# A change to a kernel

A Trainium2 kernel in Tile for eight cores. Each change is traced through the code before it is run; then its result is given, and at the end why.

## The inputs

From the reference program:

~~~python
D_MODEL = 2048
BATCH = 1
SEQ = 512
DEPTH = 2
DIFF_HEADS = 8
DIFF_QK_DIM = 64
DIFF_V_DIM = 128
DIFF_WIDTH = DIFF_HEADS * DIFF_V_DIM
MLA_HEADS = 8
MLA_Q_RANK = 512
MLA_KV_RANK = 512
MLA_NOPE_DIM = 128
MLA_ROPE_DIM = 64
MLA_V_DIM = 128
MLA_WIDTH = MLA_HEADS * MLA_V_DIM
MIX_WIDTH = DIFF_WIDTH + MLA_WIDTH
IN_SIZES = (
    DIFF_HEADS * 2 * DIFF_QK_DIM,
    DIFF_HEADS * 2 * DIFF_QK_DIM,
    DIFF_WIDTH,
    DIFF_WIDTH,
    MLA_Q_RANK,
    MLA_KV_RANK,
    MLA_ROPE_DIM,
    MLA_WIDTH,
)
IN_WIDTH = sum(IN_SIZES)
ROPE_THETA = 10000.0
NUM_BUCKETS = 32
MAX_DISTANCE = 128
BLOCK_Q = 128
EPS = 1e-6
NEG_INF = -1e30
kernel_name = "hymba_diffattn_mla_hybrid"
_drawn_inputs = setup_float32
def setup_float32(seed: int = 0) -> dict:
    key = jax.random.key(0)
    ks = jax.random.split(key, 12)
    f32 = jnp.float32
    x = jax.random.normal(ks[0], (BATCH, SEQ, D_MODEL), f32)
    norm_g = 1.0 + 0.02 * jax.random.normal(ks[1], (DEPTH, D_MODEL), f32)
    w_in = jax.random.normal(ks[2], (DEPTH, D_MODEL, IN_WIDTH), f32) * D_MODEL ** -0.5
    diff_lambda = 0.1 * jax.random.normal(ks[3], (DEPTH, 4, DIFF_QK_DIM), f32)
    diff_subln_g = 1.0 + 0.02 * jax.random.normal(ks[4], (DEPTH, DIFF_V_DIM), f32)
    rel_bias_table = 0.2 * jax.random.normal(ks[5], (NUM_BUCKETS, DIFF_HEADS), f32)
    mla_q_norm_g = 1.0 + 0.02 * jax.random.normal(ks[6], (DEPTH, MLA_Q_RANK), f32)
    w_uq = jax.random.normal(ks[7], (DEPTH, MLA_Q_RANK, MLA_HEADS * (MLA_NOPE_DIM + MLA_ROPE_DIM)), f32) * MLA_Q_RANK ** -0.5
    mla_kv_norm_g = 1.0 + 0.02 * jax.random.normal(ks[8], (DEPTH, MLA_KV_RANK), f32)
    w_ukv = jax.random.normal(ks[9], (DEPTH, MLA_KV_RANK, MLA_HEADS * (MLA_NOPE_DIM + MLA_V_DIM)), f32) * MLA_KV_RANK ** -0.5
    w_out = jax.random.normal(ks[10], (DEPTH, MIX_WIDTH, D_MODEL), f32) * MIX_WIDTH ** -0.5
    final_norm_g = 1.0 + 0.02 * jax.random.normal(ks[11], (D_MODEL,), f32)
    return {"x": x, "norm_g": norm_g, "w_in": w_in, "diff_lambda": diff_lambda,
            "diff_subln_g": diff_subln_g, "rel_bias_table": rel_bias_table,
            "mla_q_norm_g": mla_q_norm_g, "w_uq": w_uq, "mla_kv_norm_g": mla_kv_norm_g,
            "w_ukv": w_ukv, "w_out": w_out, "final_norm_g": final_norm_g}
def setup_float32(seed=0):
    import zlib
    import numpy as np
    out = dict(_drawn_inputs(seed))
    spreads = {}
    factors = {'norm_g': 3.019,
     'diff_lambda': 3.331,
     'diff_subln_g': 6.796,
     'mla_q_norm_g': 8.0,
     'mla_kv_norm_g': 8.0,
     'final_norm_g': 2.905}
    for name, (base, spread) in spreads.items():
        noise = np.random.default_rng([zlib.crc32(name.encode()), seed]).standard_normal(out[name].shape)
        drawn = base * np.exp(spread * noise) if base else spread * noise
        out[name] = __import__('jax').numpy.asarray(drawn.astype(out[name].dtype))
    for name, factor in factors.items():
        out[name] = (out[name] * factor).astype(out[name].dtype)
    return out
def setup_inputs():
    return {k: jnp.asarray(v).astype(jnp.bfloat16) for k, v in setup_float32(0).items()}
~~~

## The kernel

This version passes the check below. Parts that the changes do not touch are left out, as marked.

~~~python
import math
import ml_dtypes
import numpy as np
import concourse.bass as bass
from concourse import mybir
from concourse.libnrt import PhysicalAddress, get_dma_mask_from_physical
from concourse.replica_groups import logical_to_physical_core_id
BF = mybir.dt.bfloat16
F16 = mybir.dt.float16
F32 = mybir.dt.float32
U32 = mybir.dt.uint32
F32R = mybir.dt.float32r
ACT = mybir.ActivationFunctionType
ALU = mybir.AluOpType
AX = mybir.AxisListType
D = 2048
S = 512
EPS = 1e-6
NEG = -1e30
HS = 2.0 ** -6
GROUPS = [list(range(8))]
BC = "R p f -> S p R f"
ROWS = "R p f -> S (R p) f"
def input_shard_spec():
    eight = ("core_a", "core_b", "hbm")
    return {"x": (None, None, eight), "rel_bias_table": (None, eight)}
def _bucket(d):
    n = np.maximum(d, 0)
    nf = np.maximum(n, 1).astype(np.float32)
    large = 16 + (np.log(nf / np.float32(16)) / np.float32(math.log(8.0)) * np.float32(16)).astype(np.int32)
    large = np.minimum(large, 31)
    return np.where(n < 16, n, large)
def _constants():
    pos = np.arange(S, dtype=np.float32)
    inv = (1.0 / (10000.0 ** (np.arange(0, 64, 2, dtype=np.float32) / np.float32(64)))).astype(np.float32)
    ang = pos[:, None] * inv[None, :]
    ang = np.concatenate([ang, ang], axis=-1)
    cos, sin = np.cos(ang).T, np.sin(ang).T
    sgn = np.where(np.arange(64) < 32, -1.0, 1.0)[:, None]
    rope = np.concatenate([cos, sin * sgn], 0).astype(np.float32)
    b = _bucket(511 - np.arange(640))
    p, m = np.arange(128)[:, None], np.arange(512)[None, :]
    tab = np.zeros((128, 1664), np.float32)
    tab[:, 0:128] = np.eye(128)
# ... lines 45 to 48 left out
    for col in range(639):
        tab[b[col] if col <= 511 else 32, 1024 + col] = 1.0
    return rope, tab.astype(ml_dtypes.bfloat16)
def to_first(cc, sem, t):
    for arm in cc.tc.SwitchCoreId([mybir.EngineType.Pool]):
# ... lines 54 to 58 left out
        if rank:
# ... lines 60 to 66 left out
            )
        else:
            cc.wait_inc(sem, sum(m.bit_count() for m in masks[1:]), acquire=[t])
def kernel(tc, ins, outs):
    nc = tc.nc
    rope_np, tab_np = _constants()
    c_rope = nc.inline_tensor(rope_np, name="ropetab")
    c_tab = nc.inline_tensor(tab_np, name="bftab")
    toep = nc.dram_tensor("toep", [128, 640], BF)
    out = outs[0]
    V, A, P, T, SY = nc.vector, nc.scalar, nc.gpsimd, nc.tensor, nc.sync
    pid = nc.sync.partition_id()
    pidp = nc.gpsimd.partition_id()
    pidt = nc.tensor.partition_id()
    pidv = nc.vector.partition_id()
    A.preload_act_table_set("natural_log_exp_and_others")
    with tc.sbuf_pool(name="c", bufs=1) as cp, tc.sbuf_pool(name="w", bufs=1) as wp, tc.sbuf_pool(
        name="b", bufs=1
    ) as bp, tc.sbuf_pool(name="t", bufs=2) as tp, tc.psum_pool(name="mm", bufs=5) as mmp, tc.psum_pool(
        name="o", bufs=2
    ) as op, tc.psum_pool(name="sm", bufs=1) as smp:
        def half():
            return op.tile([128, 256], F32, name="o", tag="o")
        ET = mybir.EngineType
        man = tc.manual_schedule(engines={ET.Pool, ET.SP, ET.PE, ET.DVE, ET.Activation})
        man.__enter__()
        def mm():
            return mmp.tile([128, 512], F32, name="mm", tag="mm")
        big = bp.tile([128, 8448], BF, name="big")
        xT = big[:, 0:8192].rearrange("p (r a t) -> p r a t", r=8, a=2)
        latb = bp.tile([128, 4096], F32R, name="latg")
        partt = [bp.tile([128, 512], F32R, name=f"parts{i}") for i in range(2)]
        krg = bp.tile([128, 8, 64], F16, name="krg")
        mag = [bp.tile([128, 8, 256], F16, name=f"mag{i}") for i in range(2)]
        mbg = [bp.tile([128, 8, 256], F16, name=f"mbg{i}") for i in range(2)]
        fin = [big[:, 2112 * i : 2112 * i + 2112].rearrange("p (r f) -> p r f", r=8) for i in range(4)]
        finw = [
            big[:, 2112 * i : 2112 * i + 2112].bitcast(F32).rearrange("p (r f) -> p r f", r=8) for i in range(4)
        ]
        fsum = [t[:, :, 128] for t in finw]
        shared = [big, latb, *partt, krg, *mag, *mbg]
        col = tc.collective(replica_groups=GROUPS, shared_outs=[t[:] for t in shared], sems=27)
        cc = col.__enter__()
        sems = list(cc.sems)
        def bcast(dst, src, pattern=BC):
            s = sems.pop(0)
            inc = cc.remote_dma_broadcast_einops(dst, src, remote_sem=s, repeat=pattern)
            cc.wait_inc(s, inc, acquire=[dst])
        xown = tp.tile([128, 4, 256], BF, name="xown", bufs=8, tag="x32")
        SY.dma_start(out=xown[:], in_=ins["x"][0, :, :].rearrange("(t p) c -> p t c", p=128))
        V.memset(big[:, 8192:8448], 0.0)
        eyet = cp.tile([128, 128], BF, name="eyet")
        A.dma_start(out=eyet[:], in_=c_tab[:, 0:128])
        eyeb = eyet[:]
        rows0 = cp.tile([16, 128], BF, name="rows0")
        A.dma_start(out=rows0[:], in_=ins["norm_g"][0, :].rearrange("(k p) -> k p", p=128))
        tcol = tp.tile([32, 1], BF, name="tcol", bufs=1)
        A.dma_start(out=tcol[:], in_=ins["rel_bias_table"][:, :])
        oneh = bp.tile([33, 640], BF, name="oneh", tag="rkb")
        A.dma_start(out=oneh[:], in_=c_tab[0:33, 1024:1664])
        seltab = cp.tile([32, 384], BF, name="seltab")
        A.dma_start(out=seltab[:], in_=c_tab[0:32, 128:512])
        rows = cp.tile([18, 128], BF, name="rows")
        rows1 = cp.tile([2, 128], BF, name="rows1")
        w = [dict(), dict()]
        win = [ins["w_in"][l, :, :].rearrange("(k p) n -> p k n", p=128) for l in range(2)]
        def ds(base):
            return bass.ds(pid * 128 + base, 128)
        def load(l, nm, after=None, eng=SY):
            def go(**kw):
                d = eng.dma_start(**kw)
                if after is not None:
                    tc.add_manual_dep(
                        d.ins,
                        after.ins.name,
                        mybir.DependencyInfo(mybir.DependencyClass.Sync, mybir.DependencyReason.DATA),
                        reason="leave the queue to the exchange in front",
                    )
            if nm == "wo":
                t = wp.tile([128, 16, 256], BF, name="wo")
                go(
                    out=t[:],
                    in_=ins["w_out"][l, :, bass.ds(pid * 256, 256)].rearrange("(k p) n -> p k n", p=128),
                )
            elif nm == "uq":
                t = wp.tile([128, 4, 256], BF, name="uq")
                go(
                    out=t[:, :, 0:192],
                    in_=ins["w_uq"][l, :, bass.ds(pid * 192, 192)].rearrange("(k p) n -> p k n", p=128),
                )
            elif nm == "ukv":
                t = wp.tile([128, 4, 256], BF, name="ukv")
                go(
                    out=t[:],
                    in_=ins["w_ukv"][l, :, bass.ds(pid * 256, 256)].rearrange("(k p) n -> p k n", p=128),
                )
            elif nm == "wkr":
                t = wp.tile([128, 16, 128], BF, name="wkr")
                go(out=t[:, :, 0:64], in_=win[l][:, :, 5120:5184])
            else:
                t = wp.tile([128, 16, 128], BF, name=nm)
                base = {"wl": 4096, "wq": 0, "wk": 1024, "wv": 2048, "wa": 3072, "wb": 5184}[nm]
                if nm == "wl":
                    tv = t[:].rearrange("p (r a) n -> p a r n", a=2)
                    wv = win[l][:, :, ds(base)].rearrange("p (r a) n -> p a r n", a=2)
                    for a in range(2):
                        go(out=tv[:, a], in_=wv[:, a])
                else:
                    go(out=t[:], in_=win[l][:, :, ds(base)])
            w[l][nm] = t
        mask = cp.tile([128, 512], BF, name="mask")
        load(0, "wl")
        xob = bp.tile([128, 2, 512], BF, name="xob")
        ones_f = cp.tile([128, 128], F32, name="ones_f")
        V.memset(ones_f[:], 1.0)
        ones_r = cp.tile([128, 128], F32R, name="ones_r")
        V.tensor_copy(ones_r[:], ones_f[:])
        xs = HS * HS / D
        sele_f = cp.tile([16, 256], F32, name="sele_f")
        V.memset(sele_f[:], 0.5 * 512.0 * EPS * xs)
        zf = tp.tile([128, 512], F32, name="zf", bufs=8, tag="x32")
        V.memset(zf[:], 0.0)
        for p0 in (32, 64):
            V.tensor_copy(partt[0][p0 : 2 * p0], zf[p0 : 2 * p0])
        bxe = cp.tile([128, 1], F32, name="bxe")
        V.memset(bxe[:], EPS * EPS * HS * HS)
        bx = cp.tile([128, 1], F32, name="bx")
        V.memset(bx[:], EPS * HS * HS)
        be = cp.tile([128, 1], F32, name="be")
        V.memset(be[:], EPS)
        sqs = []
        for a in range(2):
            tr = mmp.tile([128, 512], BF, name="trb", tag="mm")
            for t in range(4):
                T.transpose(tr[:, 128 * t : 128 * t + 128], xown[:, t, 128 * a : 128 * a + 128], eyeb)
            V.tensor_copy(xob[:, a, :], tr[:])
            bcast(xT[:, :, a, :], xob[:, a, :])
            sq = tp.tile([128, 512], F32R, name="sq", bufs=4)
            sq_i = A.activation(sq[:], tr[:], ACT.Square)
            sqs.append(sq[:])
        tb = tp.tile([33, 128], BF, name="tb", bufs=1)
        P.memset(tb[:], NEG)
        P.tensor_copy(tb[0:32, :], tcol[:].to_broadcast([32, 128]))
        P.dma_start(out=rows[0:8, :], in_=ins["mla_q_norm_g"][:, :].rearrange("l (k p) -> (l k) p", p=128))
        P.dma_start(out=rows[8:16, :], in_=ins["mla_kv_norm_g"][:, :].rearrange("l (k p) -> (l k) p", p=128))
        P.dma_start(out=rows[16:18, :], in_=ins["diff_subln_g"][:, :])
        P.dma_start(
            out=rows1[:], in_=ins["norm_g"][1, bass.ds(pidp * 256, 256)].rearrange("(k p) -> k p", p=128)
        )
        gps = mmp.tile([128, 512], BF, name="trb", tag="mm")
        T.transpose(gps[:, 0:16], rows0[:], eyeb[0:16, 0:16])
        g0s = cp.tile([128, 16], F32, name="g0s")
        V.tensor_scalar_mul(g0s[:], gps[:, 0:16], HS)
        def send_sq(pieces, dst, n=512):
            ss = smp.tile([128, 512], F32, name="ss", tag="sm")
            for i, sq in enumerate(pieces):
                T.matmul(ss[:, 0:n], lhsT=ones_r[:], rhs=sq, start=(i == 0), stop=(i == len(pieces) - 1))
            row = tp.tile([2, 512], F32R, name="row", bufs=2)
            copied = V.tensor_copy(row[:, 0:n], ss[0:2, 0:n])
            bcast(dst, row[:, 0:n], ROWS)
            return copied
        wl32 = wp.tile([128, 16, 128], F32R, name="wl32", tag="wc")
        def fold(a):
            V.tensor_tensor(
                wl32[:].rearrange("p (r a) n -> p a r n", a=2)[:, a],
                w[0]["wl"][:].rearrange("p (r a) n -> p a r n", a=2)[:, a],
                g0s[:].rearrange("p (r a) -> p a r", a=2)[:, a].unsqueeze(2).to_broadcast([128, 8, 128]),
                ALU.mult,
            )
        fold(0)
        row_i = send_sq(sqs, partt[0][0:16, :])
        fold(1)
        usb = bp.tile([128, 640], BF, name="usb", tag="rqb")
        for lo, hi in ((0, 512), (512, 640)):
            u = mm()
            T.matmul(u[:, 0 : hi - lo], lhsT=tb[:], rhs=oneh[0:33, lo:hi], start=True, stop=True)
            usb_i = A.activation(usb[:, lo:hi], u[:, 0 : hi - lo], ACT.Copy)
        SY.dma_start(out=toep[:, :], in_=usb[:])
        warm = mm()
        for i in range(6):
            T.matmul(warm[:], lhsT=eyeb, rhs=xown[:, 0:2, :].rearrange("p t c -> p (t c)"), start=True, stop=True)
        load(0, "wq", row_i)
        load(0, "wk", usb_i)
        load(0, "wkr", usb_i)
        strip = cp.tile([128, 512], BF, name="strip")
        SY.dma_start(
            out=strip[:],
            in_=toep[:, :].flatten()[127 : 127 + 128 * 639].rearrange("(p f) -> p f", f=639)[:, 0:512],
        )
        load(0, "wa", usb_i)
        rope = cp.tile([128, 512], F32, name="rope")
        SY.dma_start(out=rope[:], in_=c_rope[:, :])
        SY.dma_start(out=mask[:], in_=c_tab[:, 512:1024])
        lamt = bp.tile([128, 2, 2, 2, 64], BF, name="lamt", tag="vb")
        SY.dma_start(
            out=lamt[:].rearrange("p a b c d -> p (a b c d)"),
            in_=ins["diff_lambda"][:, :, :].rearrange("l a b -> (l a b)").partition_broadcast(128),
        )
        eye16 = cp.tile([128, 128], F16, name="eye16")
        P.tensor_copy(eye16[:], eyeb)
        eyer = cp.tile([128, 128], F32R, name="eyer")
        P.tensor_copy(eyer[:], eyeb)
        sel = cp.tile([128, 386], F32R, name="sel")
        P.tensor_copy(sel[0:32, 0:384], seltab[:])
        gf = cp.tile([128, 256], BF, name="gf")
        P.dma_start(out=gf[:], in_=ins["final_norm_g"][bass.ds(pidp * 256, 256)].partition_broadcast(128))
        P.tensor_copy(sel[0:16, 128:384], sele_f[:])
        for p0 in (32, 64):
# ... lines 275 to 277 left out
        for p0 in (32, 64):
            P.tensor_copy(partt[1][p0 : 2 * p0], zf[p0 : 2 * p0])
        def rstd_b(dst, part, lo, scale, bias, n=128):
            ps = mm()
            T.matmul(ps[:], lhsT=sel[0:n, lo : lo + 128], rhs=part[0:n, :], start=True, stop=True)
            ln = tp.tile([128, 512], F32, name="ln", bufs=2)
            A.activation(ln[:], ps[:], ACT.Ln, scale=scale, bias=bias[:])
            A.activation(dst[:], ln[:], ACT.Exp, scale=-0.5)
        def rstd_c(dst, part):
            ps = smp.tile([128, 512], F32, name="ss", tag="sm")
            for i in range(4):
                T.matmul(
                    ps[:, 2 * i : 2 * i + 2],
                    lhsT=part[:, 128 * i : 128 * i + 128],
                    rhs=sel[:, 384:386],
                    start=True,
                    stop=True,
                )
            pv = ps[:, 0:8].rearrange("p (a b) -> p b a", b=2)
            ln = tp.tile([128, 2, 4], F32, name="lnc")
            A.activation(ln[:, 0], pv[:, 0], ACT.Ln, scale=xs, bias=bx[:])
            A.activation(ln[:, 1], pv[:, 1], ACT.Ln, scale=1.0 / 512, bias=bxe[:])
            A.activation(dst[:], ln[:], ACT.Exp, scale=-0.5)
        lat0 = mm()
        xh = xT.bitcast(F16)
        order0 = [(r, a) for a in range(2) for r in range(8)]
        for a in range(2):
            for r in range(8):
                x32 = tp.tile([128, 512], F32R, name="x32", bufs=8, tag="x32")
                if r % 2 or r == 6:
                    V.tensor_copy(x32[:], xT[:, r, a, :])
                else:
                    A.activation(x32[:], xT[:, r, a, :], ACT.Copy)
                T.matmul(
                    lat0[:], lhsT=wl32[:, 2 * r + a, :], rhs=x32[:], start=(a + r == 0), stop=(a == 1 and r == 7)
                )
        for r in range(8):
            V.tensor_scalar_mul(xh[:, r, 0, :], xT[:, r, 0, :], g0s[:, 2 * r : 2 * r + 1])
        gps2 = mmp.tile([128, 512], BF, name="trb", tag="mm")
        T.transpose(gps2[:, 0:18], rows[:], eyeb[0:18, 0:18])
        gc = cp.tile([128, 18], F32, name="gc")
        V.tensor_copy(
            gc[:, 0:16].rearrange("p (l s k) -> p l s k", l=2, s=2),
            gps2[:, 0:16].rearrange("p (s l k) -> p l s k", l=2, s=2),
        )
        V.tensor_copy(gc[:, 16:18], gps2[:, 16:18])
        g1s = cp.tile([128, 2], F32, name="g1s")
        gsub, glat = [], []
        for l in range(2):
            t = cp.tile([128, 1], F32, name=f"glat{l}")
            V.tensor_copy(t[:], gc[:, 8 * l : 8 + 8 * l][:, bass.ds(pidv, 1)])
            glat.append(t)
        for r in range(8):
            dst, src, g = xh[:, r, 1, :], xT[:, r, 1, :], g0s[:, 2 * r + 1 : 2 * r + 2]
            if r % 3 == 0:
                A.activation(dst, src, ACT.Copy, scale=g)
            else:
                V.tensor_scalar_mul(dst, src, g)
        man.__exit__(None, None, None)
        man = tc.manual_schedule(engines={ET.Pool, ET.SP, ET.PE})
        man.__enter__()
        for l in range(2):
            t = cp.tile([128, 1], F32, name=f"gsub{l}")
            V.tensor_scalar_mul(t[:], gc[:, 16 + l : 17 + l], 1.0 - (0.8 - 0.6 * math.exp(-0.3 * l)))
            gsub.append(t)
        def h(k):
            return xh[:, k // 2, k % 2, :]
        ks = [2 * r + a for r, a in order0]
        xres = bp.tile([128, 2, 512], F32R, name="xres")
        for l in range(2):
            L0 = l == 0
            W = w[l]
            def proj(dst, wt, c0=0, n=512):
                for i, k in enumerate(ks):
                    last = T.matmul(
                        dst[:, c0 : c0 + n], lhsT=wt[:, k, :], rhs=h(k)[:, c0 : c0 + n], start=(i == 0), stop=(i == 15)
                    )
                return last
            rsb = bp.tile([128, 512], F32, name="rsb")
            qp = mm()
            if L0:
                lat = lat0
            else:
                lat = mm()
                proj(lat, W["wl"], 0, 256)
                send_last()
                proj(qp, W["wq"], 0, 256)
                proj(lat, W["wl"], 256, 256)
            if 1:
                latg = latb[:, 0:2048].bitcast(F16).rearrange("p (r t) -> p r t", r=8)
            lats = bp.tile([128, 512], F16, name="lats")
            A.activation(lats[:], lat[:], ACT.Copy, scale=glat[l][:])
            bcast(latg, lats[:])
            sq = tp.tile([128, 512], F32R, name="sq", bufs=4)
            A.activation(sq[:], lat[:], ACT.Square)
            rstd_b(rsb, partt[l], 0, xs, bx, 16)
            if L0:
                proj(qp, W["wq"])
            else:
                proj(qp, W["wq"], 256, 256)
            row_i = send_sq([sq[:]], partt[l][16:32, :])
            P.tensor_copy(W["wkr"][:, :, 64:96], W["wkr"][:, :, 32:64])
            P.tensor_copy(W["wkr"][:, :, 96:128], W["wkr"][:, :, 0:32])
            for nm in ("uq", "ukv", "wb") if L0 else ("uq", "ukv"):
                load(l, nm, row_i)
            qT = bp.tile([128, 512], F16, name="qT")
            V.scalar_tensor_tensor(qT[:], qp[:], 0.125, rsb[:], ALU.mult, ALU.mult)
            kp = mm()
            proj(kp, W["wk"])
            kT = bp.tile([128, 512], F16, name="kT")
            V.tensor_tensor(kT[:], kp[:], rsb[:], ALU.mult)
            if L0:
                pr = bp.tile([128, 4, 64], F32, name="lpr", tag="mbT")
                lv = lamt[:].rearrange("p l a b d -> p (l a) b d")
                tc.keep_in_program_order(V.tensor_tensor(pr[:], lv[:, :, 0, :], lv[:, :, 1, :], ALU.mult))
                lsm = cp.tile([128, 4], F32, name="lsm")
                V.tensor_reduce(lsm[:], pr[:], axis=AX.X, op=ALU.add)
                lex = cp.tile([128, 4], F32, name="lex")
                A.activation(lex[:], lsm[:], ACT.Exp)
                neglam = []
                for m in range(2):
                    nl = cp.tile([128, 1], F32, name=f"nl{m}")
                    V.tensor_sub(nl[:], lex[:, 2 * m + 1 : 2 * m + 2], lex[:, 2 * m : 2 * m + 1])
                    V.tensor_scalar_add(nl[:], nl[:], -(0.8 - 0.6 * math.exp(-0.3 * m)))
                    neglam.append(nl)
            if L0:
                gps3 = mmp.tile([128, 512], BF, name="trb", tag="mm")
                T.transpose(gps3[:, 0:2], rows1[:], eyeb[0:2, 0:2])
                V.tensor_scalar_mul(g1s[:], gps3[:, 0:2], HS)
            krp = mm()
            for n, k in enumerate(ks):
                T.matmul(
                    krp[:, 0:64],
                    lhsT=W["wkr"][:, k, :],
                    rhs=h(k)[:, bass.ds(pidt * 64, 64)],
                    start=(n == 0),
                    stop=(n == 15),
                )
            if 0:
                wc = wp.tile([128, 2, 4, 256], F32R, name="wc", tag="wc")
                P.tensor_copy(wc[:, 0], W["uq"][:])
                P.tensor_copy(wc[:, 1], W["ukv"][:])
                wuq, wukv = wc[:, 0], wc[:, 1]
            else:
                wuq, wukv = W["uq"][:], W["ukv"][:]
            es = {}
            def softmax_tile(s, i, add, rc_dst, ss_dst):
                N = 128 * (i + 1)
                sb = tp.tile([128, 512], F32, name="sb", bufs=8, tag="x32")
                nm = tp.tile([128, 1], F32, name="nm", bufs=8)
                V.tensor_tensor_reduce(
                    sb[:, 0:N], s[:, 0:N], add[:, 384 - 128 * i : 512], -1.0, 3e38, ALU.add, ALU.min, nm[:]
                )
                e = tp.tile([128, 512], F16, name="e", bufs=12)
                A.activation(e[:, 0:N], sb[:, 0:N], ACT.Exp, bias=nm[:], scale=-1.0, accum_out=ss_dst)
                return e
            def diff_S(i):
                N = 128 * (i + 1)
                ssum = tp.tile([128, 2], F32, name="ssum", bufs=8)
                rc = tp.tile([128, 2], F32, name="rc", bufs=8)
                ee = []
                for m in range(2):
                    s = half() if i == 1 else mm()
                    T.matmul(
                        s[:, 0:N],
                        lhsT=qT[64 * m : 64 * m + 64, 128 * i : 128 * i + 128],
                        rhs=kT[64 * m : 64 * m + 64, 0:N],
                        start=True,
                        stop=True,
                    )
                    ee.append(softmax_tile(s, i, strip, None, ssum[:, m : m + 1]))
                def finish():
                    V.reciprocal(rc[:], ssum[:])
                    P.tensor_scalar_mul(rc[:, 1:2], rc[:, 1:2], neglam[l][:])
                    P.tensor_scalar_mul(ee[0][:, 0:N], ee[0][:, 0:N], rc[:, 0:1])
                    es["d", i] = (ee[1], eye16)
                def combine():
                    V.scalar_tensor_tensor(ee[1][:, 0:N], ee[1][:, 0:N], rc[:, 1:2], ee[0][:, 0:N], ALU.mult, ALU.add)
                return finish, combine
            def mla_S(i):
                N = 128 * (i + 1)
                ssum = tp.tile([128, 2], F32, name="ssum", bufs=8)
                s = half() if i == 1 else mm()
                T.matmul(s[:, 0:N], lhsT=qn[:, 128 * i : 128 * i + 128], rhs=kn[:, 0:N], start=True, stop=False)
                T.matmul(s[:, 0:N], lhsT=qr[:, 128 * i : 128 * i + 128], rhs=krT[:, 0:N], start=False, stop=True)
                e = softmax_tile(s, i, mask, None, ssum[:, 0:1])
                def finish():
                    rc = tp.tile([128, 2], F32, name="rc", bufs=8)
                    V.reciprocal(rc[:, 0:1], ssum[:, 0:1])
                    dg = tp.tile([128, 128], F16, name="dg", bufs=4)
                    P.tensor_scalar_mul(dg[:], eye16[:], rc[:, 0:1])
                    es["m", i] = (e, dg)
                return finish
            def weights_mm(kind, i):
                e, dg = es[kind, i]
                tr = mm()
                for j in range(i + 1):
                    c = slice(128 * j, 128 * j + 128)
                    T.matmul(tr[:, c], lhsT=e[:, c], rhs=dg[:], start=True, stop=True)
                return tr, 128 * (i + 1)
            def weights_T(kind, i):
                tr, N = weights_mm(kind, i)
                wT = tp.tile([128, 512], F16, name="wT", bufs=5)
                if kind == "m" and i < 3:
                    V.tensor_copy(wT[:, 0:N], tr[:, 0:N])
                else:
                    A.activation(wT[:, 0:N], tr[:, 0:N], ACT.Copy)
                return wT
            def attend(wT, i, vt, oT):
                for j in range(i + 1):
                    T.matmul(
                        oT[:, 128 * (i % 2) : 128 * (i % 2) + 128],
                        lhsT=vt[:, j, :],
                        rhs=wT[:, 128 * j : 128 * j + 128],
                        start=(j == 0),
                        stop=(j == i),
                    )
            def gate(ps):
                z = tp.tile([128, 512], F32, name="z", bufs=8, tag="x32")
                sg = tp.tile([128, 512], F32, name="sg", bufs=8, tag="x32")
                hc = [slice(0, 256), slice(256, 512)]
                V.tensor_tensor(z[:], ps[:], rsb[:], ALU.mult)
                z_i = V.tensor_scalar_max(z[:], z[:], -80.0)
                def act0():
                    for c in hc:
                        A.activation(sg[:, c], z[:, c], ACT.Exp, scale=-1.0)
                def act1():
                    for c in hc:
                        A.activation(sg[:, c], sg[:, c], ACT.Ln, bias=1.0)
                    for c in hc:
                        A.activation(sg[:, c], sg[:, c], ACT.Exp, scale=-1.0)
                def mul():
                    V.tensor_tensor(z[:], z[:], sg[:], ALU.mult)
                return z, z_i, act0, act1, mul
            def part(ps, wt, lo, hi):
                for i in range(lo, hi):
                    T.matmul(ps[:], lhsT=wt[:, ks[i], :], rhs=h(ks[i]), start=(i == 0), stop=(i == 15))
            man.__exit__(None, None, None)
            man = tc.manual_schedule(engines={ET.Pool, ET.SP, ET.PE, ET.DVE, ET.Activation})
            man.__enter__()
            rqb = bp.tile([128, 512], F32, name="rqb", tag="rqb")
            rkb = bp.tile([128, 512], F32, name="rkb", tag="rkb")
            rcols = bp.tile([128, 2, 4], F32, name="rcols")
            rsc, rkc = rcols[:, 0], rcols[:, 1]
            sc = 192.0 ** -0.5
            zps = mm()
            part(zps, W["wa"], 0, 4)
            f0, w0 = diff_S(0)
            f1, w1 = diff_S(1)
            f0()
            part(zps, W["wa"], 4, 7)
            f2, w2 = diff_S(2)
            f1()
            krf = bp.tile([128, 64], F32, name="krf")
            V.tensor_tensor(krf[:], krp[:, 0:64], rsb[:, bass.ds(pidv * 64, 64)], ALU.mult)
            kr1 = tp.tile([128, 64], F32, name="kr1")
            V.tensor_tensor(kr1[:], krf[:], rope[:, bass.ds(pidv * 64, 64)], ALU.mult)
            kr4 = tp.tile([64, 64], F32, name="kr4")
            V.tensor_copy(kr4[:], kr1[64:128, :])
            krs = tp.tile([128, 64], F16, name="krs")
            V.tensor_tensor(krs[0:64, :], kr1[0:64, :], kr4[:], ALU.add)
            krs_i = V.tensor_copy(krs[64:128, :], krs[0:64, :])
            bcast(krg[:], krs[:])
            for nm in ("wv", "wo") if L0 else ("wb", "wv", "wo"):
                load(l, nm, krs_i)
            P.tensor_copy(W["uq"][:, :, 192:224], W["uq"][:, :, 160:192])
            P.tensor_copy(W["uq"][:, :, 224:256], W["uq"][:, :, 128:160])
            part(zps, W["wa"], 7, 12)
            rstd_b(rqb, partt[l], 128, 1.0 / 512, bxe)
            f3, w3 = diff_S(3)
            f2()
            part(zps, W["wa"], 12, 16)
            rstd_b(rkb, partt[l], 256, 1.0 / 512, bxe)
            rstd_c(rcols, partt[l])
            za, za_i, za_act0, za_act1, za_mul = gate(zps)
            f3()
            if L0:
                for nm in ("wl", "wq", "wkr"):
                    load(1, nm, za_i)
            def up(wt, lo, hi, base):
                u = mm()
                for j in range(4):
                    T.matmul(u[:], lhsT=wt[:, j, lo:hi], rhs=latg[:, base + j, :], start=(j == 0), stop=(j == 3))
                return u
            MD = F32R if L0 else F16
            u = up(wuq, 0, 128, 0)
            qn = bp.tile([128, 512], MD, name="qn")
            V.scalar_tensor_tensor(qn[:], u[:], sc, rqb[:], ALU.mult, ALU.mult)
            u = up(wukv, 0, 128, 4)
            kn = bp.tile([128, 512], MD, name="kn")
            V.tensor_tensor(kn[:], u[:], rkb[:], ALU.mult)
            ropeq = bp.tile([128, 512], F32, name="ropeq")
            V.scalar_tensor_tensor(ropeq[:], rope[:], sc, rqb[:], ALU.mult, ALU.mult)
            u = up(wuq, 128, 256, 0)
            qr = bp.tile([128, 512], F16, name="qr")
# ... lines 573 to 592 left out
            maT = bp.tile([128, 512], F16, name="maT")
            def diff_out(hf, o):
                c = slice(256 * hf, 256 * hf + 256)
                sqo = tp.tile([128, 512], F32R, name="sq", bufs=4)
                A.activation(sqo[:, c], o[:], ACT.Square)
                ss = smp.tile([128, 512], F32, name="ss", tag="sm")
                ln = tp.tile([128, 512], F32, name="ln", bufs=2)
                V.scalar_tensor_tensor(za[:, c], o[:], gsub[l][:], za[:, c], ALU.mult, ALU.mult)
                def rest():
                    T.matmul(ss[:, c], lhsT=ones_r[:], rhs=sqo[:, c], start=True, stop=True)
                    A.activation(ln[:, c], ss[:, c], ACT.Ln, scale=1.0 / 128, bias=be[:])
                    A.activation(ln[:, c], ln[:, c], ACT.Exp, scale=-0.5)
                def send():
                    V.tensor_tensor(maT[:, c], za[:, c], ln[:, c], ALU.mult)
                    bcast(mag[hf][:], maT[:, c])
                return rest, send
            vb = bp.tile([128, 4, 128], F16, name="vb", tag="vb")
            mbT = bp.tile([128, 512], F16, name="mbT", tag="mbT")
            def mla_out(hf, o):
                c = slice(256 * hf, 256 * hf + 256)
                mb_i = V.tensor_tensor(mbT[:, c], o[:], zb[:, c], ALU.mult)
                bcast(mbg[hf][:], mbT[:, c])
                return mb_i
            def op_part(acc, a, hf, base, lo=0, hi=8):
                src = mbg if base else mag
                for r in range(lo, hi):
                    T.matmul(
                        acc[:, 0:256],
                        lhsT=W["wo"][:, base + r, 128 * a : 128 * a + 128],
                        rhs=src[hf][:, r, :],
                        start=(base + r == 0),
                        stop=(base + r == 15),
                    )
# ... lines 626 to 644 left out
            v = bp.tile([128, 4, 128], F16, name="v")
            vp = mm()
            def v_mm(t, lo=0, hi=16):
                for n in range(lo, hi):
                    k = ks[n]
                    T.matmul(
                        vp[:, 128 * t : 128 * t + 128],
                        lhsT=h(k)[:, 128 * t : 128 * t + 128],
                        rhs=W["wv"][:, k, :],
                        start=(n == 0),
                        stop=(n == 15),
                    )
            def v_out(lo):
                V.tensor_tensor(
                    v[:, lo : lo + 2],
                    vp[:, 128 * lo : 128 * lo + 256].rearrange("p (t d) -> p t d", d=128),
                    rsc[:, lo : lo + 2].unsqueeze(2).to_broadcast([128, 2, 128]),
                    ALU.mult,
                )
# ... lines 664 to 723 left out
            if L0:
                halves = []
                for hf in range(2):
                    c = slice(256 * hf, 256 * hf + 256)
                    sqs = []
                    for a in range(2):
# ... lines 730 to 736 left out
                        hs = tp.tile([128, 256], F16, name="hs", bufs=4)
                        A.activation(hs[:], xres[:, a, c].bitcast(F32), ACT.Copy, scale=g1s[:, a : a + 1])
                        bcast(xh[:, :, a, c], hs[:])
                        sq = tp.tile([128, 512], F32R, name="sq", bufs=4)
# ... lines 741 to 748 left out
                def send_last():
                    copied = send_sq(halves[1], partt[1][0:16, 256:512], 256)
                    load(1, "wk", copied)
                    load(1, "wa", copied)
            else:
                obt = latb[:].bitcast(BF).rearrange("p (i f) -> p i f", i=4)
                def token_tile(i):
                    if i < 2:
                        f = early[i]
                    else:
                        f = mm()
                        tok_part(f, i, 0)
                    tok_part(f, i, 8)
                    junk2 = tp.tile([128, 256], F32, name="junk2", bufs=8, tag="x32")
                    V.tensor_tensor(fin[i][:, 0, 0:256], f[:, 0:256], gf[:], ALU.mult)
                    A.activation(junk2[:], f[:, 0:256], ACT.Square, accum_out=fsum[i][:, 0:1])
                    to_first(cc, sems.pop(0), finw[i][:, :, 0:129])
                tots = [tp.tile([128, 1], F32, name="tot", bufs=4) for _ in range(4)]
                def total(i):
                    V.tensor_reduce(tots[i][:], fsum[i], axis=AX.X, op=ALU.add)
                    A.activation(tots[i][:], tots[i][:], ACT.Ln, scale=1.0 / D, bias=be[:])
                    A.activation(tots[i][:], tots[i][:], ACT.Exp, scale=-0.5)
                def scale(i):
                    tot = tots[i]
                    ob = obt[:, i, :]
                    ob = ob.rearrange("p (r f) -> p r f", r=8)
                    n = 8 if i == 1 else 6
                    V.tensor_scalar_mul(ob[:, 0:n], fin[i][:, 0:n, 0:256], tot[:])
                    if n < 8:
                        A.activation(ob[:, n:8], fin[i][:, n:8, 0:256], ACT.Copy, scale=tot[:])
# ... lines 779 to 797 left out
~~~

## The check

Each version is built for the chip and then run in the instruction-level simulator with its race detector on. The run must end, and the outputs must be finite and agree with the reference within bounds. A version can fail by a data race, a semaphore race, a deadlock, NaN or inf, wrong values, a read of memory that it has not written, or a refusal by the build. The simulator fills memory that was never written with NaN and refuses most reads of bytes that still belong to an earlier tile. Tile gives a tile its slot at its first write; tiles of one tag take their slots in the order in which the code first writes them, while other ready work may be reordered; a deadlock over slots is found when the kernel is built.

## Change 1, to the kernel above

~~~diff
--- before.py
+++ after.py
@@ -23,7 +23,7 @@
 ROWS = "R p f -> S (R p) f"
 def input_shard_spec():
     eight = ("core_a", "core_b", "hbm")
-    return {"x": (None, None, eight), "rel_bias_table": (None, eight)}
+    return {"rel_bias_table": (None, eight)}
 def _bucket(d):
     n = np.maximum(d, 0)
     nf = np.maximum(n, 1).astype(np.float32)
@@ -112,8 +112,12 @@
             s = sems.pop(0)
             inc = cc.remote_dma_broadcast_einops(dst, src, remote_sem=s, repeat=pattern)
             cc.wait_inc(s, inc, acquire=[dst])
-        xown = tp.tile([128, 4, 256], BF, name="xown", bufs=8, tag="x32")
-        SY.dma_start(out=xown[:], in_=ins["x"][0, :, :].rearrange("(t p) c -> p t c", p=128))
+        xall = bp.tile([128, 4, 2048], BF, name="xall")
+        xv = ins["x"][0, :, :].rearrange("(t p) c -> p t c", p=128)
+        def load_x(g):
+            c = slice(512 * g, 512 * g + 512)
+            SY.dma_start(out=xall[:, :, c], in_=xv[:, :, c])
+        load_x(0)
         V.memset(big[:, 8192:8448], 0.0)
         eyet = cp.tile([128, 128], BF, name="eyet")
         A.dma_start(out=eyet[:], in_=c_tab[:, 0:128])
@@ -175,7 +179,12 @@
                     go(out=t[:], in_=win[l][:, :, ds(base)])
             w[l][nm] = t
         mask = cp.tile([128, 512], BF, name="mask")
-        load(0, "wl")
+        wl0 = wp.tile([128, 16, 128], BF, name="wl")
+        for hf in range(2):
+            SY.dma_start(out=wl0[:, 8 * hf : 8 * hf + 8], in_=win[0][:, 8 * hf : 8 * hf + 8, ds(4096)])
+            load_x(1 + hf)
+        load_x(3)
+        xob = bp.tile([128, 2, 512], BF, name="xob")
         xob = bp.tile([128, 2, 512], BF, name="xob")
         ones_f = cp.tile([128, 128], F32, name="ones_f")
         V.memset(ones_f[:], 1.0)
@@ -194,16 +203,6 @@
         V.memset(bx[:], EPS * HS * HS)
         be = cp.tile([128, 1], F32, name="be")
         V.memset(be[:], EPS)
-        sqs = []
-        for a in range(2):
-            tr = mmp.tile([128, 512], BF, name="trb", tag="mm")
-            for t in range(4):
-                T.transpose(tr[:, 128 * t : 128 * t + 128], xown[:, t, 128 * a : 128 * a + 128], eyeb)
-            V.tensor_copy(xob[:, a, :], tr[:])
-            bcast(xT[:, :, a, :], xob[:, a, :])
-            sq = tp.tile([128, 512], F32R, name="sq", bufs=4)
-            sq_i = A.activation(sq[:], tr[:], ACT.Square)
-            sqs.append(sq[:])
         tb = tp.tile([33, 128], BF, name="tb", bufs=1)
         P.memset(tb[:], NEG)
         P.tensor_copy(tb[0:32, :], tcol[:].to_broadcast([32, 128]))
@@ -217,8 +216,8 @@
         T.transpose(gps[:, 0:16], rows0[:], eyeb[0:16, 0:16])
         g0s = cp.tile([128, 16], F32, name="g0s")
         V.tensor_scalar_mul(g0s[:], gps[:, 0:16], HS)
-        def send_sq(pieces, dst, n=512):
-            ss = smp.tile([128, 512], F32, name="ss", tag="sm")
+        def send_sq(pieces, dst, n=512, first=False):
+            ss = mm() if first else smp.tile([128, 512], F32, name="ss", tag="sm")
             for i, sq in enumerate(pieces):
                 T.matmul(ss[:, 0:n], lhsT=ones_r[:], rhs=sq, start=(i == 0), stop=(i == len(pieces) - 1))
             row = tp.tile([2, 512], F32R, name="row", bufs=2)
@@ -226,42 +225,19 @@
             bcast(dst, row[:, 0:n], ROWS)
             return copied
         wl32 = wp.tile([128, 16, 128], F32R, name="wl32", tag="wc")
-        def fold(a):
+        def fold(hf):
+            c = slice(8 * hf, 8 * hf + 8)
             V.tensor_tensor(
-                wl32[:].rearrange("p (r a) n -> p a r n", a=2)[:, a],
-                w[0]["wl"][:].rearrange("p (r a) n -> p a r n", a=2)[:, a],
-                g0s[:].rearrange("p (r a) -> p a r", a=2)[:, a].unsqueeze(2).to_broadcast([128, 8, 128]),
-                ALU.mult,
+                wl32[:, c], wl0[:, c], g0s[:, c].unsqueeze(2).to_broadcast([128, 8, 128]), ALU.mult
             )
-        fold(0)
-        row_i = send_sq(sqs, partt[0][0:16, :])
-        fold(1)
         usb = bp.tile([128, 640], BF, name="usb", tag="rqb")
         for lo, hi in ((0, 512), (512, 640)):
             u = mm()
             T.matmul(u[:, 0 : hi - lo], lhsT=tb[:], rhs=oneh[0:33, lo:hi], start=True, stop=True)
             usb_i = A.activation(usb[:, lo:hi], u[:, 0 : hi - lo], ACT.Copy)
         SY.dma_start(out=toep[:, :], in_=usb[:])
-        warm = mm()
-        for i in range(6):
-            T.matmul(warm[:], lhsT=eyeb, rhs=xown[:, 0:2, :].rearrange("p t c -> p (t c)"), start=True, stop=True)
-        load(0, "wq", row_i)
-        load(0, "wk", usb_i)
-        load(0, "wkr", usb_i)
-        strip = cp.tile([128, 512], BF, name="strip")
-        SY.dma_start(
-            out=strip[:],
-            in_=toep[:, :].flatten()[127 : 127 + 128 * 639].rearrange("(p f) -> p f", f=639)[:, 0:512],
-        )
-        load(0, "wa", usb_i)
-        rope = cp.tile([128, 512], F32, name="rope")
-        SY.dma_start(out=rope[:], in_=c_rope[:, :])
-        SY.dma_start(out=mask[:], in_=c_tab[:, 512:1024])
-        lamt = bp.tile([128, 2, 2, 2, 64], BF, name="lamt", tag="vb")
-        SY.dma_start(
-            out=lamt[:].rearrange("p a b c d -> p (a b c d)"),
-            in_=ins["diff_lambda"][:, :, :].rearrange("l a b -> (l a b)").partition_broadcast(128),
-        )
+        load(0, "wq")
+        load(0, "wk")
         eye16 = cp.tile([128, 128], F16, name="eye16")
         P.tensor_copy(eye16[:], eyeb)
         eyer = cp.tile([128, 128], F32R, name="eyer")
@@ -298,21 +274,70 @@
             A.activation(ln[:, 0], pv[:, 0], ACT.Ln, scale=xs, bias=bx[:])
             A.activation(ln[:, 1], pv[:, 1], ACT.Ln, scale=1.0 / 512, bias=bxe[:])
             A.activation(dst[:], ln[:], ACT.Exp, scale=-0.5)
-        lat0 = mm()
-        xh = xT.bitcast(F16)
-        order0 = [(r, a) for a in range(2) for r in range(8)]
+        lat0 = smp.tile([128, 512], F32, name="lat0", tag="sm")
+        xh = big[:, 0:8192].bitcast(F16).rearrange("p (r a t) -> p r a t", r=8, a=2)
+        x32s = [None] * 16
+        def turn(g):
+            for k in range(4 * g, 4 * g + 4):
+                tr = mmp.tile([128, 512], BF, name="trb", tag="mm")
+                for t in range(4):
+                    T.transpose(tr[:, 128 * t : 128 * t + 128], xall[:, t, 128 * k : 128 * k + 128], eyeb)
+                x32s[k] = tp.tile([128, 512], F32R, name="x32", bufs=8, tag="x32")
+                if k % 2:
+                    V.tensor_copy(x32s[k][:], tr[:])
+                else:
+                    A.activation(x32s[k][:], tr[:], ACT.Copy)
+        def lat_x(g):
+            for k in range(4 * g, 4 * g + 4):
+                T.matmul(lat0[:], lhsT=wl32[:, k, :], rhs=x32s[k][:], start=(k == 0), stop=(k == 15))
+        def scale_x(g):
+            for k in range(4 * g, 4 * g + 4):
+                eng = V if k % 2 else P
+                eng.tensor_scalar_mul(xh[:, k // 2, k % 2, :], x32s[k][:].bitcast(F32), g0s[:, k : k + 1])
+        turn(0)
+        warm = mm()
+        for i in range(6):
+            T.matmul(warm[:], lhsT=eyeb, rhs=xall[:, 0, 0:512], start=True, stop=True)
+        fold(0)
+        turn(1)
+        scale_x(0)
+        lat_x(0)
+        fold(1)
+        lat_x(1)
+        turn(2)
+        scale_x(1)
+        lat_x(2)
+        turn(3)
+        scale_x(2)
+        lat_x(3)
+        sqs = []
         for a in range(2):
-            for r in range(8):
-                x32 = tp.tile([128, 512], F32R, name="x32", bufs=8, tag="x32")
-                if r % 2 or r == 6:
-                    V.tensor_copy(x32[:], xT[:, r, a, :])
-                else:
-                    A.activation(x32[:], xT[:, r, a, :], ACT.Copy)
-                T.matmul(
-                    lat0[:], lhsT=wl32[:, 2 * r + a, :], rhs=x32[:], start=(a + r == 0), stop=(a == 1 and r == 7)
+            tr = mmp.tile([128, 512], BF, name="trb", tag="mm")
+            for t in range(4):
+                T.transpose(
+                    tr[:, 128 * t : 128 * t + 128], xall[:, t, bass.ds(pidt * 256 + 128 * a, 128)], eyeb
                 )
-        for r in range(8):
-            V.tensor_scalar_mul(xh[:, r, 0, :], xT[:, r, 0, :], g0s[:, 2 * r : 2 * r + 1])
+            V.tensor_copy(xob[:, a, :], tr[:])
+            sq = tp.tile([128, 512], F32R, name="sq", bufs=4)
+            A.activation(sq[:], xob[:, a, :], ACT.Square)
+            sqs.append(sq[:])
+        scale_x(3)
+        row_i = send_sq(sqs, partt[0][0:16, :], first=True)
+        load(0, "wkr", row_i)
+        strip = cp.tile([128, 512], BF, name="strip")
+        SY.dma_start(
+            out=strip[:],
+            in_=toep[:, :].flatten()[127 : 127 + 128 * 639].rearrange("(p f) -> p f", f=639)[:, 0:512],
+        )
+        load(0, "wa", row_i)
+        rope = cp.tile([128, 512], F32, name="rope")
+        SY.dma_start(out=rope[:], in_=c_rope[:, :])
+        SY.dma_start(out=mask[:], in_=c_tab[:, 512:1024])
+        lamt = bp.tile([128, 2, 2, 2, 64], BF, name="lamt", tag="vb")
+        SY.dma_start(
+            out=lamt[:].rearrange("p a b c d -> p (a b c d)"),
+            in_=ins["diff_lambda"][:, :, :].rearrange("l a b -> (l a b)").partition_broadcast(128),
+        )
         gps2 = mmp.tile([128, 512], BF, name="trb", tag="mm")
         T.transpose(gps2[:, 0:18], rows[:], eyeb[0:18, 0:18])
         gc = cp.tile([128, 18], F32, name="gc")
@@ -327,12 +352,6 @@
             t = cp.tile([128, 1], F32, name=f"glat{l}")
             V.tensor_copy(t[:], gc[:, 8 * l : 8 + 8 * l][:, bass.ds(pidv, 1)])
             glat.append(t)
-        for r in range(8):
-            dst, src, g = xh[:, r, 1, :], xT[:, r, 1, :], g0s[:, 2 * r + 1 : 2 * r + 2]
-            if r % 3 == 0:
-                A.activation(dst, src, ACT.Copy, scale=g)
-            else:
-                V.tensor_scalar_mul(dst, src, g)
         man.__exit__(None, None, None)
         man = tc.manual_schedule(engines={ET.Pool, ET.SP, ET.PE})
         man.__enter__()
@@ -342,11 +361,11 @@
             gsub.append(t)
         def h(k):
             return xh[:, k // 2, k % 2, :]
-        ks = [2 * r + a for r, a in order0]
         xres = bp.tile([128, 2, 512], F32R, name="xres")
         for l in range(2):
             L0 = l == 0
             W = w[l]
+            ks = list(range(16)) if L0 else [2 * r + a for a in range(2) for r in range(8)]
             def proj(dst, wt, c0=0, n=512):
                 for i, k in enumerate(ks):
                     last = T.matmul(
@@ -370,10 +389,10 @@
             bcast(latg, lats[:])
             sq = tp.tile([128, 512], F32R, name="sq", bufs=4)
             A.activation(sq[:], lat[:], ACT.Square)
-            rstd_b(rsb, partt[l], 0, xs, bx, 16)
             if L0:
                 proj(qp, W["wq"])
-            else:
+            rstd_b(rsb, partt[l], 0, xs, bx, 16)
+            if not L0:
                 proj(qp, W["wq"], 256, 256)
             row_i = send_sq([sq[:]], partt[l][16:32, :])
             P.tensor_copy(W["wkr"][:, :, 64:96], W["wkr"][:, :, 32:64])
~~~

### Trace

1. The hunks, in order.
 - `input_shard_spec`: `x` is no longer sharded, so each core sees [1, 512, 2048].
 - `xown` (tag `x32`) goes. `xall` [128, 4, 2048] BF comes in pool `bp`, with four column loads `load_x(g)`.
 - `load(0, "wl")` becomes `wl0` (name `wl`) in two halves. `xob` is declared twice.
 - The own-slice transposes and the two `bcast(xT...)` go.
 - `send_sq` gains `first`. `fold` works on halves of k.
 - `wq` and `wk` loads lose their `after`. `wkr`, `strip`, `wa`, `rope`, `mask` and `lamt` loads move later.
 - `lat0` moves to tag `sm`. `turn`, `lat_x` and `scale_x` build x32 and `xh` locally. Own slices are then transposed with `pidt`.
 - The second `xh` scaling goes. `ks` depends on the layer. `rstd_b` moves behind `proj(qp, W["wq"])`.

2. Input reach. `xv` is [128, 4, 2048]; `load_x` covers columns 0:512, 512:1024, 1024:1536 and 1536:2048, so all of `xall` is written. `turn(0)` reads k = 0..3, columns 0:512. `turn(3)` reads k = 12..15, up to column 2048. The own slice `pidt * 256 + 128 * a` ends at 7·256 + 128 + 128 = 2048. All of it lies in bounds and is written first.

3. Does anything still read `w[0]["wl"]`? The only layer-0 reader was the old `fold`, which now reads `wl0`. In layer 0 `lat = lat0`, so `W["wl"]` is not touched. `load(1, "wl", za_i)` reuses the name's slot after `wl0` is last read by `fold(1)`. The dictionary has no missing key.

4. Does the double `xob` take two slots of one? The first tile is never written, and a slot is given at the first write. The second is written by `V.tensor_copy(xob[:, a, :], tr[:])` and gets the only slot, so no wait arises.

5. Tag `x32`, 8 slots: can it deadlock? `zf` takes one, k = 0..6 take seven, and k = 7 needs `zf` released. Its readers are V copies early on and Pool copies, which precede every `scale_x` on the Pool queue. k = 8..11 need x32 0..3: `scale_x(0)` and `lat_x(0)` stand before `turn(2)`. k = 12..15 need 4..7: `lat_x(1)` and `scale_x(1)` stand before `turn(3)`. Later x32 users need `scale_x(2)` and `scale_x(3)`, already issued. No cycle.

6. PSUM: 5 + 2 + 1 = 8 banks, unchanged. `lat0` holds the single `sm` slot. The first `send_sq` uses `mm()` because of `first=True`. The next `sm` user is `send_sq([sq[:]], partt[l][16:32, :])`, after `lats` and `sq` have read `lat0`. `lat_x` starts at k = 0 and stops at k = 15 with no other group in that bank. `turn` takes four `mm` slots, each freed by its copy on V or A. These lines close the slot question.

7. `xh` values and operands. `scale_x` writes all 16 k across calls 0..3, on V for odd k and Pool for even k, SBUF to SBUF with g0s in fp32; Pool touches no PSUM. h(k) = x·g0·HS as before. `lat0` uses wl·g0s against x, the same sum over k. The layer-0 order of `ks` covers 0..15 once each.

8. Semaphores. Old pops: 2 for x, 1 row, 7 per layer (lats, row, krs, mag 2, mbg 2) = 14, 4 `hs`, 2 rows for the halves, 4 `to_first`: 27, matching `sems=27`. Now 25 are popped and two are left over; no wait names them. Layer-1 broadcasts into `xh` keep their own semaphore and acquire.

9. The moved `rstd_b` still reads `partt[0]` after the row broadcast's wait; `qp` holds one `mm` slot meanwhile and `rsb` is needed only after it. `strip` still reads `toep` after its store, as a tracked dependency.

10. Space. `xall` adds 4·2048·2 = 16384 bytes per partition under its own tag in a `bufs=1` pool, while tag `x32` keeps eight slots of 2048, so dropping `xown` returns nothing. A total in bytes is due, with tiny tiles padded to 32.
 - Pool `c`: eyet 256, rows0 256, seltab 768, rows 256, rows1 256, mask 1024, ones 1024, sele_f 1024, bxe/bx/be 96, g0s 64, strip 1024, rope 2048, eye16 256, eyer 512, sel 1568, gf 512, gc 96, and 288 of g1s, glat, gsub, lsm, lex, nl: 11328.
 - Pool `w`: seven of 4096, wo 8192, uq and ukv 4096, wc 8192: 49152.
 - Pool `b`: big 16896, latg 16384, parts 4096, krg 1024, mag 8192, mbg 8192 (54784); rkb and rqb 4096, xob 2048, vb 1024, xres 4096, rsb 2048, lats, qT, kT, mbT 4096, krf and rcols 288, qn, kn, ropeq 6144, qr, maT, v 3072: 81696. With `xall`: 98080.
 - Pool `t`: x32 16384, tcol 32, sq 8192, tb 256, row 4096, ln 4096, lnc 64, nm 256, e 12288, ssum and rc 512, dg 1024, wT 5120, kr1, kr4, krs 1280, hs 2048, tot 128: 55776.

11. Sum: 11328 + 49152 + 98080 + 55776 = 214336 bytes. The Trainium skill's SBUF page gives 224 KiB active per partition and about 208 KiB after the 16 KiB descriptor scratch, that is 212992. The printed tiles alone pass that by 1344 bytes. Whatever is made in the omitted lines only adds. The version before stands at 197952 plus any hidden tiles, which fits. Could `xall` overlay a dead tile? It carries no shared tag and all four pools are open at once, so no printed line lets it.

12. Weighing. Data flow, slots, banks and semaphores close: the riskiest new access, the x32 reuse at k = 8, closes with `scale_x(0)` and `lat_x(0)` before `turn(2)`. The space total does not close, and it would be met first, while the kernel is built. Doubt remains because the margin is small and the page's limit is approximate. The forecast is a refusal for lack of SBUF space.

Verdict before the run: the build refuses it (chance of passing: 30 in 100).

### Result

The version was refused by the build.

~~~text
ValueError: Not enough space for pool "t" with 54.46875 kb per partition, max_allocated=0 in MemoryType.SB. There was 53 kb per partition left
Pool allocated at kernel.py:102
~~~

## Trying a fix

Steps 10 and 11 found this fault. Step 10's 55776 bytes for pool `t` are the message's 54.46875 kb. The 53 kb left are 54272 bytes, so 1504 are missing, and `xall` brought 16384. Sharing its slot with `xres`, declared after the last read of `xall`, returns 4096.

~~~diff
--- before.py
+++ after.py
@@ -113,5 +113,5 @@
             inc = cc.remote_dma_broadcast_einops(dst, src, remote_sem=s, repeat=pattern)
             cc.wait_inc(s, inc, acquire=[dst])
-        xall = bp.tile([128, 4, 2048], BF, name="xall")
+        xall = bp.tile([128, 4, 2048], BF, name="xall", tag="xres")
         xv = ins["x"][0, :, :].rearrange("(t p) c -> p t c", p=128)
         def load_x(g):
@@ -362,5 +362,5 @@
         def h(k):
             return xh[:, k // 2, k % 2, :]
-        xres = bp.tile([128, 2, 512], F32R, name="xres")
+        xres = bp.tile([128, 2, 512], F32R, name="xres", tag="xres")
         for l in range(2):
             L0 = l == 0
~~~

The tag keeps one slot of 16384 bytes, pool `b` shrinks by 4096, and pool `t` then has 2592 bytes to spare. The first write of `xres` waits for the own-slice transposes, which stand before the layer loop and need nothing from `xres`, so no cycle forms. The remaining risk is a second fault that the refusal hid: the dynamic `pidt` slice in a transpose, the unwritten first `xob`, or two unused semaphores. Chance of passing: 77 in 100.

The patched version passed the check.

The passing run confirms that the shared slot frees enough space and that the layer-0 data flow holds in the simulator; the patched version was not run on a chip. The patch cures the fault and keeps every part of the change. It gives up only separate storage: the first write of `xres` must follow the last read of `xall`. That first write stands in left-out lines, so its place rests on the declaration, on the printed read for `hs` and on the run. The doubled `xob` line could be deleted as tidying, though it is no fault.

## Why change 1 failed

The rule that decides is that a pool must fit in what the other open pools leave, which comes from the message. Before the change no `xall` existed: pool `t` needed the same 55776 bytes, and the message's 54272 bytes plus these 16384 left it 70656. Dropping `xown` could not pay for it: it was one user of tag `x32`, whose eight slots stay for `zf`, `x32`, `sb`, `z`, `sg` and `junk2`. Two tiles with disjoint lives may share one slot, sized to the larger.

On a chip. The build refuses this version, so no program exists and nothing reaches a chip.

The trace in hindsight. The forecast was right. Steps 10 and 11 decided it, and both hold. Recounted, the other three pools hold 11328 + 49152 + 98080 = 158560 printed bytes, and the total is 214336, as written.

Step 11's 1344 bytes over rests on the page's 212992 limit, so it lies somewhat below the shortage that the build reports. Its remark that no printed line lets `xall` overlay a dead tile is true of the version as it stood: the patched version had to add the shared tag, and `xres` was not dead but not yet written.

Step 8's count of 25 rests partly on left-out lines, such as the first half's row and the calls of `send` and `mla_out`. The result settles step 12's doubt about the small margin. The slot, bank and semaphore findings of steps 5 to 8 agree with the patched version, which keeps those lines and passed.

To carry over. When a change adds an SBUF tile with its own tag, add up every pool in bytes. A dropped tile returns nothing if the other users of its tag keep the same number of slots and the same slot size.
